# Two layers mixing attention, SSD, retention and LRU, then a gated FFN

A Trainium2 kernel in Tile, and a series of changes to it. Each change is traced through the code, then its result is given.

For each of two layers the kernel projects the transposed activations through 24 input tiles, runs latent attention, an LRU scan, chunked SSD and chunked retention, projects the joined result, and finishes with two layer norms around a gated FFN. In the projections and the attention scores the operands are split into `hi` and `lo` float32r parts, so each block of such a product is three matmuls into one PSUM bank on TensorE, while VectorE, ScalarE and GpSimd do the elementwise work. `merge` interleaves a core list of steps with filler steps, and `pending` delays each `to_x` transposition by up to `LAG = 2` token tiles. Buffers are tagged tiles: twelve `T`, four `P` and eight `H` slots, five each of `wh` and `wl`, and PSUM banks `A` (2), `O` (2) and `B` (4). Semaphores are generated from the recorded accesses, and a tile's slot is released after its last access.

## The inputs

The reference program's inputs, by name, type and shape:

~~~text
x: float32 [1, 1024, 1024]
positions: int32 [1, 1024]
w_in: float32 [2, 1024, 2964]
mla_g_q: float32 [2, 256]
mla_w_uq: float32 [2, 256, 192]
mla_g_kv: float32 [2, 128]
mla_w_ukv: float32 [2, 128, 384]
ssd_conv_w: float32 [2, 4, 768]
ssd_conv_b: float32 [2, 768]
ssd_dt_bias: float32 [2, 4]
ssd_a_log: float32 [2, 4]
ssd_d: float32 [2, 4]
ssd_norm_g: float32 [2, 256]
ret_gn_g: float32 [2, 256]
ret_gn_b: float32 [2, 256]
lru_conv_w: float32 [2, 4, 256]
lru_conv_b: float32 [2, 256]
lru_w_a: float32 [2, 4, 64, 64]
lru_b_a: float32 [2, 256]
lru_w_x: float32 [2, 4, 64, 64]
lru_b_x: float32 [2, 256]
lru_a_param: float32 [2, 256]
w_out: float32 [2, 1024, 1024]
ln1_g: float32 [2, 1024]
ln1_b: float32 [2, 1024]
w_ffn_in: float32 [2, 1024, 5632]
w_ffn_out: float32 [2, 2816, 1024]
ln2_g: float32 [2, 1024]
ln2_b: float32 [2, 1024]
~~~

## The kernel

This version passes the check below.

~~~python
import math
from contextlib import ExitStack
import numpy as np
import concourse.bass as bass
import concourse.tile as tile
from concourse import mybir
from concourse._compat import with_exitstack
F32 = mybir.dt.float32
F32R = mybir.dt.float32r
BF16 = mybir.dt.bfloat16
I32 = mybir.dt.int32
AF = mybir.ActivationFunctionType
ALU = mybir.AluOpType
AX = mybir.AxisListType
DM = 1024
S = 1024
DEPTH = 2
DFF = 2816
NF = DFF // 128
KT = DM // 128
NT = S // 128
EPS = 1e-5
ALPHA = (2.0 * DEPTH) ** 0.25
GELU_A = math.sqrt(0.044715)
GELU_C = math.sqrt(2.0 / math.pi)
LAG = 2
WO = (0, 3, 1, 2)
C_ID, C_TRI, C_NEG, C_RM, C_DQ, C_BM, C_KD, C_CD, C_SEL, C_BO, C_ROT, C_ONE, C_PI, NCON = (
    0, 128, 256, 384, 896, 1152, 1280, 1284, 1286, 1414, 1416, 1428, 1429, 1430)
P_LW, P_LB, P_BA, P_BX, P_AP, P_XW, P_XB, P_GQ, P_GKV, P_NG, P_GNG, P_GNB, P_DS, P_DTB, P_AL, NPAR = (
    0, 8, 10, 12, 14, 16, 40, 46, 48, 49, 51, 53, 55, 57, 61, 65)
IN_TILES = ["cq0", "cq1", "ckv", "krdt", "lx0", "lx1", "xs0", "xs1", "B0", "B1", "C0", "C1",
            "rk0", "rk1", "rq0", "rq1", "rv0", "rv1", "lg0", "lg1", "z0", "z1", "rg0", "rg1"]
IN_START = {"cq": 0, "ckv": 256, "z": 400, "xs": 656, "B": 912, "C": 1168,
            "rq": 1428, "rk": 1684, "rv": 1940, "rg": 2196, "lx": 2452, "lg": 2708}
def constants():
    c = np.zeros((128, NCON), np.float64)
    p = np.arange(128)
    c[:, C_ID:C_ID + 128] = np.eye(128)
    c[:, C_TRI:C_TRI + 128] = p[:, None] <= p[None, :]
    c[:, C_NEG:C_NEG + 128] = np.where(p[None, :] > p[:, None], -1e30, 0.0)
    lg = np.log1p(-(2.0 ** (-5.0 - np.arange(4)))).astype(np.float32).astype(np.float64)
    for h in range(4):
        c[:, C_RM + 128 * h:C_RM + 128 * h + 128] = np.where(
            p[None, :] >= p[:, None], 0.125 * np.exp(-lg[h] * (p[:, None] + 1.0)), 0.0)
        c[:, C_KD + h] = 0.125 * np.exp(lg[h] * (127.0 - p))
    for q in range(2):
        hh = 2 * q + p // 64
        c[:, C_DQ + 128 * q:C_DQ + 128 * q + 128] = np.exp(lg[hh][:, None] * (p[None, :] + 1.0))
        c[:, C_CD + q] = np.exp(lg[hh] * 128.0)
    c[:, C_BM:C_BM + 128] = (p[:, None] // 64) == (p[None, :] // 64)
    for r in range(32):
        for b in (32, 96):
            for a in (0, 32):
                c[a + r, C_SEL + b + r % 16] = 1.0
                c[a + r, C_SEL + b + 16 + r % 16] = 1.0
    c[:, C_BO] = p < 64
    c[:, C_BO + 1] = p >= 64
    inv16 = (10000.0 ** (-np.arange(0, 16, 2) / 16)).astype(np.float32)
    inv64 = (10000.0 ** (-np.arange(0, 64, 2) / 64)).astype(np.float32)
    half = np.float64(np.float32(np.pi / 2))
    r = p % 64
    rope = r >= 32
    cosr = rope & (r < 48)
    c[:, C_ROT] = np.where(rope, inv16[r % 8], 0.0)
    c[:, C_ROT + 1] = np.where(cosr, 0.25, 0.0)
    c[:, C_ROT + 2] = np.where(cosr, half, 0.0)
    c[:, C_ROT + 3] = np.where(rope & ~cosr & (r < 56), -1.0, 1.0)
    c[:, C_ROT + 4] = inv64[p % 32]
    c[:, C_ROT + 5] = 0.25
    c[:, C_ROT + 6] = half
    c[:, C_ROT + 7] = 1.0
    c[:, C_ROT + 8] = inv64[p % 32]
    c[:, C_ROT + 11] = np.where(r < 32, -1.0, 1.0)
    c[:, C_ONE] = 1.0
    c[:, C_PI] = math.e
    return c.astype(np.float32)
@with_exitstack
def trunk(ctx, tc, xT, xtok, pos, w_in, w_att, w_lru, w_out, w_f1, w_f2, par, ln, con, out, dbg=None, depth=DEPTH, stop=None):
    nc = tc.nc
    V, A, G, PE = nc.vector, nc.scalar, nc.gpsimd, nc.tensor
    cp = ctx.enter_context(tc.tile_pool(name="cp", bufs=1))
    xp = ctx.enter_context(tc.tile_pool(name="xp", bufs=1))
    wp = ctx.enter_context(tc.tile_pool(name="wp", bufs=1))
    tp = ctx.enter_context(tc.tile_pool(name="tp", bufs=1))
    sp = ctx.enter_context(tc.tile_pool(name="sp", bufs=2))
    pp = ctx.enter_context(tc.tile_pool(name="pp", bufs=1, space=bass.MemoryType.PSUM))
    dp = ctx.enter_context(tc.tile_pool(name="dp", bufs=1, space=bass.MemoryType.DRAM))
    def T(name, dt=F32):
        return tp.tile([128, 1024], dt, name=name, tag="T", bufs=12)
    def Pt(name, dt=F32):
        return tp.tile([128, 1024], dt, name=name, tag="P", bufs=4)
    def H(name, dt=F32):
        return tp.tile([128, 512], dt, name=name, tag="H", bufs=8)
    def small(name, n, dt=F32, bufs=1):
        return sp.tile([128, n], dt, name=name, bufs=bufs)
    def bankA():
        return pp.tile([128, 512], F32, name="pa", tag="A", bufs=2)
    def bankO():
        return pp.tile([128, 512], F32, name="po", tag="O", bufs=2)
    def bankB():
        return pp.tile([128, 512], F32, name="pb", tag="B", bufs=4)
    def tt(out, a, b, op, eng=V):
        eng.tensor_tensor(out=out, in0=a, in1=b, op=op)
    def ts(out, a, s1, s2, o0, o1, eng=V):
        if s2 is None:
            eng.tensor_scalar(out=out, in0=a, scalar1=s1, scalar2=None, op0=o0)
        else:
            eng.tensor_scalar(out=out, in0=a, scalar1=s1, scalar2=s2, op0=o0, op1=o1)
    def stt(out, a, s, b, o0, o1):
        V.scalar_tensor_tensor(out=out, in0=a, scalar=s, in1=b, op0=o0, op1=o1)
    def act(out, a, f, **k):
        A.activation(out=out, in_=a, func=f, **k)
    def bc(ap, n):
        return ap.unsqueeze(len(ap.shape)).to_broadcast(list(ap.shape) + [n])
    def bmid(ap, n):
        return ap.unsqueeze(1).to_broadcast([ap.shape[0], n] + list(ap.shape[1:]))
    def dump(name, ap, sl=None):
        if dbg is not None and name in dbg:
            d = dbg[name]
            nc.sync.dma_start(out=d if sl is None else d[sl], in_=ap)
    def mm(out, l, r, start, stop):
        PE.matmul(out=out, lhsT=l, rhs=r, start=start, stop=stop)
    cst = cp.tile([128, NCON], F32, name="cst")
    nc.scalar.dma_start(out=cst, in_=con)
    ident = cst[:, C_ID:C_ID + 128]
    tri = cst[:, C_TRI:C_TRI + 128]
    one = cst[:, C_ONE:C_ONE + 1]
    identb = cp.tile([128, 128], BF16, name="identb")
    negb = cp.tile([128, 128], BF16, name="negb")
    sel = cp.tile([128, 128], F32R, name="sel")
    V.tensor_copy(out=identb, in_=ident)
    V.tensor_copy(out=negb, in_=cst[:, C_NEG:C_NEG + 128])
    V.tensor_copy(out=sel, in_=cst[:, C_SEL:C_SEL + 128])
    mhalf = cp.tile([128, 32], F32, name="mhalf")
    V.memset(mhalf, -0.5)
    xh = xp.tile([128, KT, S], F32R, name="xh")
    xl = xp.tile([128, KT, S], F32R, name="xl")
    tab_d = dp.tile([3, 128, S], F32, name="tab_d")
    x2_d = dp.tile([NT, 128, DM], F32, name="x2_d")
    def sub_f32(out, raw, hi):
        tt(out, raw, hi.bitcast(F32), ALU.subtract)
    def load_w(src, n=1024):
        raw = wp.tile([128, 1024], F32, name="raw", tag="raw", bufs=2)
        nc.sync.dma_start(out=raw[:, :n], in_=src)
        hi = wp.tile([128, 1024], F32R, name="wh", tag="wh", bufs=5)
        lo = wp.tile([128, 1024], F32R, name="wl", tag="wl", bufs=5)
        A.copy(out=hi[:, :n], in_=raw[:, :n])
        sub_f32(lo[:, :n], raw[:, :n], hi[:, :n])
        return hi, lo
    def rstd(out, ssq, scale, eps, n):
        t = small("rst", 32)
        ts(t[:, :n], ssq, scale, eps, ALU.mult, ALU.add)
        G.tensor_tensor(out=out, in0=t[:, :n], in1=mhalf[:, :n], op=ALU.pow)
    def softplus(out, x, n):
        ax = small("spa", 32)[:, :n]
        e = small("spe", 32)[:, :n]
        r = small("spr", 32)[:, :n]
        z = small("spz", 32)[:, :n]
        q = small("spq", 32)[:, :n]
        stt(ax, x, -1.0, x, ALU.mult, ALU.max)
        ts(ax, ax, -1.0, None, ALU.mult, None)
        G.tensor_tensor(out=e, in0=cst[:, C_PI:C_PI + 1].to_broadcast([128, n]), in1=ax, op=ALU.pow)
        ts(r, e, 2.0, None, ALU.add, None)
        V.reciprocal(out=r, in_=r)
        tt(z, e, r, ALU.mult)
        tt(q, z, z, ALU.mult)
        ts(r, q, 1.0 / 17.0, None, ALU.mult, None)
        for k in (15, 13, 11, 9, 7, 5, 3):
            stt(r, r, 1.0 / k, q, ALU.add, ALU.mult)
        stt(r, r, 1.0, z, ALU.add, ALU.mult)
        ts(e, x, 0.0, None, ALU.max, None)
        stt(out, r, 2.0, e, ALU.mult, ALU.add)
    pending = []
    def flush(n=0):
        while len(pending) > n:
            pending.pop(0)()
    def product(ps, wh, wl, c):
        for k in range(KT):
            mm(ps, wh[:, k], xh[:, k, c], k == 0, False)
            mm(ps, wh[:, k], xl[:, k, c], False, False)
            mm(ps, wl[:, k], xh[:, k, c], False, k == KT - 1)
    HALF = [slice(0, 512), slice(512, 1024)]
    def fm_steps(src, evac):
        w = []
        def step(hf):
            if hf == 0:
                w.extend(x_.rearrange("p (k m) -> p k m", k=KT) for x_ in load_w(src))
            ps = bankA()
            product(ps, w[0], w[1], HALF[hf])
            evac(hf, HALF[hf], ps)
            flush()
        return [lambda: step(0), lambda: step(1)]
    def run(*lists):
        for l in lists:
            for f in l:
                f()
    def merge(core, filler):
        n, m, j = len(core), len(filler), 0
        for i, f in enumerate(core):
            f()
            while j < m and (j + 1) * n <= (i + 1) * m:
                filler[j]()
                j += 1
        run(filler[j:])
    def row(ap, c):
        return ap[:, c:c + 1]
    def rope_table(i):
        posi, posf = T("posi", I32), T("posf")
        nc.scalar.dma_start(out=posi, in_=pos)
        V.tensor_copy(out=posf, in_=posi)
        c = C_ROT + 4 * i
        ang = T("ang")
        k = T("kk")
        ts(ang, posf, cst[:, c:c + 1], None, ALU.mult, None)
        ts(k, ang, 1.0 / (2 * math.pi), cst[:, c + 1:c + 2], ALU.mult, ALU.add)
        ts(k, k, 12582912.0, None, ALU.add, None)
        ts(k, k, -12582912.0, None, ALU.add, None)
        c1 = 6.28125
        c2 = float(np.float32(np.floor((2 * math.pi - c1) * 2 ** 20) / 2 ** 20))
        c3 = float(np.float32(2 * math.pi - c1 - c2))
        for cc in (c1, c2, c3):
            stt(ang, k, -cc, ang, ALU.mult, ALU.add)
        ts(ang, ang, cst[:, c + 2:c + 3], 3.1415925, ALU.add, ALU.min)
        ts(ang, ang, -3.1415925, None, ALU.max, None)
        act(ang, ang, AF.Sin)
        ts(ang, ang, cst[:, c + 3:c + 4], None, ALU.mult, None)
        if i == 0:
            V.memset(ang[0:32], 1.0)
            V.memset(ang[64:96], 1.0)
        nc.sync.dma_start(out=tab_d[i], in_=ang)
    def load_x():
        for hf in range(2):
            for k in range(KT):
                raw = H("x0")
                (nc.sync if k % 2 else nc.scalar).dma_start(out=raw, in_=xT[k, :, HALF[hf]])
                A.copy(out=xh[:, k, HALF[hf]], in_=raw)
                sub_f32(xl[:, k, HALF[hf]], raw, xh[:, k, HALF[hf]])
    for L in range(depth):
        pr = sp.tile([128, NPAR], F32, name="pr")
        nc.scalar.dma_start(out=pr, in_=par[L])
        hp = sp.tile([128, NPAR], F32, name="hp")
        ts(hp, pr, 0.5, None, ALU.mult, None)
        it = {n: i for i, n in enumerate(IN_TILES)}
        def in_steps(n, evac):
            return fm_steps(w_in[L, it[n]], evac)
        def raw_steps(n, box, after=None, pool=Pt, half=None):
            def ev(hf, c, ps):
                if hf == 0:
                    box.append(pool("r_" + n))
                A.copy(out=box[0][:, c], in_=ps)
                if half is not None:
                    half(box[0], c)
            st = in_steps(n, ev)
            if after is None:
                return st
            def second():
                st[1]()
                after(box[0])
            return [st[0], second]
        cqh, cql, sq = [], [], []
        for i in range(2):
            h_, l_, s_ = T("cqh", F32R), T("cql", F32R), Pt("cqs")
            def ev(hf, c, ps):
                act(s_[:, c], ps, AF.Square)
                act(h_[:, c], ps, AF.Identity, scale=row(pr, P_GQ + i))
                stt(l_[:, c], ps, row(pr, P_GQ + i), h_[:, c].bitcast(F32), ALU.mult, ALU.subtract)
            st = in_steps(f"cq{i}", ev)
            if L == 0 and i == 0:
                load_x()
            run(st)
            cqh.append(h_), cql.append(l_), sq.append(s_)
        ckr, cks = T("ckr"), Pt("cks")
        def ev(hf, c, ps):
            act(cks[:, c], ps, AF.Square)
            act(ckr[:, c], ps, AF.Identity, scale=row(pr, P_GKV))
        run(in_steps("ckv", ev))
        if L == 0:
            rope_table(0)
        box = []
        run(raw_steps("krdt", box))
        krdt = box[0]
        tq = T("tq")
        nc.scalar.dma_start(out=tq, in_=tab_d[0])
        ssq = bankB()
        for t in range(NT):
            c = slice(128 * t, 128 * t + 128)
            mm(ssq[:, t:t + 1], sq[0][:, c], one, True, False)
            mm(ssq[:, t:t + 1], sq[1][:, c], one, False, True)
        for t in range(NT):
            c = slice(128 * t, 128 * t + 128)
            mm(ssq[:, 8 + t:9 + t], cks[:, c], one, True, True)
        scq = small("scq", 8)
        rkv = small("rkv", 8)
        rstd(rkv, ssq[:, 8:16], 1.0 / 128, EPS, 8)
        rstd(scq, ssq[:, 0:8], 1.0 / 256, EPS, 8)
        ts(scq, scq, 48.0 ** -0.5, None, ALU.mult, None)
        nscq = small("nscq", 8)
        ts(nscq, scq, -1.0, None, ALU.mult, None)
        lxb = [[], []]
        lx_steps = raw_steps("lx0", lxb[0]) + raw_steps("lx1", lxb[1])
        wah, wal = load_w(w_att[L])
        wqh, wql = (w[:, 0:512].rearrange("p (k m) -> p k m", k=2) for w in (wah, wal))
        wkh, wkl = wah[:, 512:1024], wal[:, 512:1024]
        qh, ql = [], []
        for p in range(2):
            h_ = wp.tile([128, 1024], F32R, name="qh", tag="wh", bufs=5)
            l_ = wp.tile([128, 1024], F32R, name="ql", tag="wl", bufs=5)
            m = slice(128 * p, 128 * p + 128)
            for c in HALF:
                ps = bankB()
                for k in range(2):
                    mm(ps, wqh[:, k, m], cqh[k][:, c], k == 0, False)
                    mm(ps, wqh[:, k, m], cql[k][:, c], False, False)
                    mm(ps, wql[:, k, m], cqh[k][:, c], False, k == 1)
                qr = H("qr")
                tt(qr, ps, tq[:, c], ALU.mult)
                A.copy(out=h_[:, c], in_=qr)
                sub_f32(l_[:, c], qr, h_[:, c])
            qh.append(h_), ql.append(l_)
        run(lx_steps[:1])
        ckh, ckl = T("ckh", F32R), T("ckl", F32R)
        for hf, c in enumerate(HALF):
            ps = bankB()
            for t in range(4):
                mm(ps[:, 128 * t:128 * t + 128], row(rkv, 4 * hf + t).to_broadcast([128, 128]), ident, True, True)
            tt(ckr[:, c], ckr[:, c], ps, ALU.mult)
            A.copy(out=ckh[:, c], in_=ckr[:, c])
            sub_f32(ckl[:, c], ckr[:, c], ckh[:, c])
        rot = T("rot", F32R)
        q32 = slice(32, 64)
        tt(krdt[q32], krdt[q32], tq[q32], ALU.mult)
        A.copy(out=rot[0:32], in_=krdt[q32])
        A.copy(out=rot[q32], in_=krdt[q32])
        sub_f32(rot[q32], krdt[q32], rot[q32])
        dps = bankB()
        for t in range(NT):
            PE.transpose(out=dps[:, 4 * t:4 * t + 4], in_=krdt[0:4, 128 * t:128 * t + 128], identity=ident[0:4, 0:4])
        dt_ = small("dt", 32)
        tt(dt_.rearrange("p (c h) -> p c h", h=4), dps[:, 0:32].rearrange("p (c h) -> p c h", h=4),
           bmid(pr[:, P_DTB:P_DTB + 4], 8), ALU.add)
        kh, kl = [], []
        for p in range(2):
            h_, l_ = T("kh", F32R), T("kl", F32R)
            m = slice(128 * p, 128 * p + 128)
            for c in HALF:
                ps = bankB()
                mm(ps, wkh[:, m], ckh[:, c], True, False)
                mm(ps, wkh[:, m], ckl[:, c], False, False)
                mm(ps, wkl[:, m], ckh[:, c], False, False)
                mm(ps, sel[0:64], rot[0:64, c], False, True)
                A.copy(out=h_[:, c], in_=ps)
                sub_f32(l_[:, c], ps, h_[:, c])
            kh.append(h_), kl.append(l_)
        vt = [T("vt"), T("vt")]
        for g in range(4):
            ps = bankB()
            for j in range(2):
                t = 2 * g + j
                c = slice(128 * t, 128 * t + 128)
                o = ps[:, 256 * j:256 * j + 256]
                mm(o, ckh[:, c], wkh[:, 256:512], True, False)
                mm(o, ckh[:, c], wkl[:, 256:512], False, False)
                mm(o, ckl[:, c], wkh[:, 256:512], False, True)
            A.copy(out=vt[g // 2][:, 512 * (g % 2):512 * (g % 2) + 512], in_=ps)
        run(lx_steps[1:2])
        ya = []
        probs, pts = {}, {}
        def att_scores(p, i, j):
            nk = i + 1
            r = slice(64 * j, 64 * j + 64)
            qc = slice(128 * i, 128 * i + 128)
            nb = (nk + 3) // 4
            mx, sm = small("mx", 2, bufs=4), small("sm", 2, bufs=4)
            sc = []
            for b in range(nb):
                n = min(512, 128 * nk - 512 * b)
                kc = slice(512 * b, 512 * b + n)
                ps = bankB()
                last = b == nb - 1
                mm(ps[:, :n], qh[p][r, qc], kh[p][r, kc], True, False)
                mm(ps[:, :n], ql[p][r, qc], kh[p][r, kc], False, False)
                mm(ps[:, :n], qh[p][r, qc], kl[p][r, kc], False, not last)
                if last:
                    mm(ps[:, n - 128:n], identb, negb, False, True)
                V.tensor_reduce(out=mx[:, b:b + 1], in_=ps[:, :n], axis=AX.X, op=ALU.max)
                sc.append((ps, n))
            if nb == 2:
                tt(mx[:, 0:1], mx[:, 0:1], mx[:, 1:2], ALU.max)
            bias = small("bias", 1, bufs=4)
            tt(bias, mx[:, 0:1], nscq[:, i:i + 1], ALU.mult)
            pr_ = []
            for b, (ps, n) in enumerate(sc):
                pb = H("pb")
                act(pb[:, :n], ps[:, :n], AF.Exp, scale=row(scq, i), bias=bias, accum_out=sm[:, b:b + 1])
                pr_.append((pb, n))
            if nb == 2:
                tt(sm[:, 0:1], sm[:, 0:1], sm[:, 1:2], ALU.add)
            rs = small("rs", 1, bufs=4)
            V.reciprocal(out=rs, in_=sm[:, 0:1])
            for pb, n in pr_:
                ts(pb[:, :n], pb[:, :n], rs, None, ALU.mult, None)
            probs[p, i, j] = pr_
        def att_transpose(p, i, j):
            tl = []
            for pb, n in probs.pop((p, i, j)):
                ps = bankO()
                for b in range(n // 128):
                    PE.transpose(out=ps[:, 128 * b:128 * b + 128], in_=pb[:, 128 * b:128 * b + 128], identity=ident)
                th = H("pt")
                if j:
                    V.tensor_copy(out=th[:, :n], in_=ps[:, :n])
                else:
                    A.copy(out=th[:, :n], in_=ps[:, :n])
                tl.append(th)
            pts[p, i, j] = tl
        def att_out(p, i):
            if i == 0:
                ya.append([wp.tile([128, 1024], F32R, name="ya", tag=g, bufs=5) for g in ("wh", "wl")])
            po = bankO()[:, 0:128]
            t2 = [pts.pop((p, i, j)) for j in range(2)]
            for b in range(i + 1):
                bc_ = slice(128 * (b % 4), 128 * (b % 4) + 128)
                v = vt[b // 4].rearrange("p (t e) -> p t e", t=4)[:, b % 4]
                for j in range(2):
                    h = 2 * p + j
                    mm(po[64 * j:64 * j + 64], v[:, 64 * h:64 * h + 64], t2[j][b // 4][:, bc_], b == 0, b == i)
            c = slice(128 * i, 128 * i + 128)
            A.copy(out=ya[p][0][:, c], in_=po)
            sub_f32(ya[p][1][:, c], po, ya[p][0][:, c])
        units = [(p, i, j) for p in range(2) for i in range(NT) for j in range(2)]
        def att_step(n):
            if n < len(units):
                att_scores(*units[n])
            if 0 <= n - 2 < len(units):
                att_transpose(*units[n - 2])
                if units[n - 2][2] == 1:
                    att_out(*units[n - 2][:2])
        att_steps = [lambda n=n: att_step(n) for n in range(len(units) + 2)]
        def conv(dst, src, wcol, bcol):
            ts(dst, src, wcol(3), bcol, ALU.mult, ALU.add)
            for s in (1, 2, 3):
                stt(dst[:, s:], src[:, :S - s], wcol(3 - s), dst[:, s:], ALU.mult, ALU.add)
        s8 = small("s8", 2)
        nap = small("nap", 2)
        yd = []
        lru = {}
        def lru_prep():
            lru["w"] = H("wlr").rearrange("p (a b) -> p a b", a=4)
            nc.scalar.dma_start(out=lru["w"], in_=w_lru[L])
            ts(nap, pr[:, P_AP:P_AP + 2], -1.0, None, ALU.mult, None)
            softplus(s8, nap, 2)
            ts(s8, s8, -4.0, None, ALU.mult, None)
        def lru_gates(i):
            u, av, iv = T("u"), T("av"), T("iv")
            conv(u, lxb[i][0], lambda k: row(pr, P_LW + 4 * i + k), row(pr, P_LB + i))
            for g, dst, b in ((0, av, P_BA), (1, iv, P_BX)):
                for c in HALF:
                    ps = bankB()
                    mm(ps, lru["w"][:, 2 * i + g], u[:, c], True, True)
                    act(dst[:, c], ps, AF.Tanh, scale=0.5, bias=row(hp, b + i))
            lru[i] = u, av, iv
        def lru_scan(i):
            u, av, iv = lru[i]
            th = T("th")
            act(th, av, AF.Tanh, scale=row(s8, i), bias=row(s8, i))
            act(av, av, AF.Exp, scale=row(s8, i), bias=row(s8, i))
            stt(iv, iv, 1.0, u, ALU.add, ALU.mult)
            act(u, av, AF.Square)
            stt(th, u, 1.0, th, ALU.add, ALU.mult)
            act(th, th, AF.Sqrt, scale=-1.0)
            tt(iv, iv, th, ALU.mult)
            V.tensor_tensor_scan(out=th, data0=av, data1=iv, initial=0.0, op0=ALU.mult, op1=ALU.add)
            yd.append(th)
        ea = small("ea", 4)
        dtv, at, acs, dte, cdec = (small(n, 32) for n in ("dtv", "at", "acs", "dte", "cdec"))
        def ssd_dt():
            G.tensor_tensor(out=ea, in0=cst[:, C_PI:C_PI + 1].to_broadcast([128, 4]), in1=pr[:, P_AL:P_AL + 4], op=ALU.pow)
            softplus(dtv, dt_, 32)
            stt(at.rearrange("p (c h) -> p c h", h=4), dtv.rearrange("p (c h) -> p c h", h=4), -1.0, bmid(ea, 8),
                ALU.mult, ALU.mult)
            ps = bankB()
            mm(ps[:, 0:32], tri, at, True, True)
            mm(ps[:, 32:64], one.to_broadcast([128, 128]), at, True, True)
            V.tensor_copy(out=acs, in_=ps[:, 0:32])
            tt(dte, ps[:, 32:64], acs, ALU.subtract)
            act(dte, dte, AF.Exp)
            act(cdec, ps[:, 32:64], AF.Exp)
            tt(dte, dte, dtv, ALU.mult)
        xbc = {}
        def xbc_steps(n):
            j = ("xs0", "xs1", "B0", "B1", "C0", "C1").index(n)
            def after(raw):
                u = T("cv")
                conv(u, raw, lambda k: row(hp, P_XW + 4 * j + k), row(hp, P_XB + j))
                act(raw, u, AF.Tanh)
                stt(u, raw, 1.0, u, ALU.add, ALU.mult)
                xbc[n] = u
            return raw_steps(n, [], after)
        filler = [lru_prep] + lx_steps[2:3] + [lambda: lru_gates(0)] + lx_steps[3:] + [lambda: lru_scan(0), lambda: lru_gates(1)]
        filler += xbc_steps("xs0") + [lambda: lru_scan(1)] + xbc_steps("xs1") + xbc_steps("B0")
        merge(att_steps, filler)
        if stop == "mla":
            return
        run([ssd_dt], xbc_steps("B1"), xbc_steps("C0"), xbc_steps("C1"))
        xs, Bf, Cf = ([xbc[n + "0"], xbc[n + "1"]] for n in ("xs", "B", "C"))
        state = [None]
        def ssd_chunk(c):
            cc = slice(128 * c, 128 * c + 128)
            d4 = slice(4 * c, 4 * c + 4)
            st = state[0]
            tr_ = bankB()
            for i in range(2):
                PE.transpose(out=tr_[:, 128 * i:128 * i + 128], in_=xs[i][:, cc], identity=ident)
                PE.transpose(out=tr_[:, 256 + 128 * i:384 + 128 * i], in_=Bf[i][:, cc], identity=ident)
            xd = H("xd")
            x4 = tr_[:, 0:256].rearrange("p (h e) -> p h e", h=4)
            tt(xd[:, 0:256].rearrange("p (h e) -> p h e", h=4), x4, bc(dtv[:, d4], 64), ALU.mult)
            tt(xd[:, 256:512].rearrange("p (h e) -> p h e", h=4), x4, bc(dte[:, d4], 64), ALU.mult)
            bg = H("bg")
            A.copy(out=bg[:, 0:256], in_=tr_[:, 256:512])
            gp = bankB()
            for g in range(2):
                mm(gp[:, 128 * g:128 * g + 128], Bf[g][:, cc], Cf[g][:, cc], True, True)
            tt(bg[:, 256:512].rearrange("p (g l) -> p g l", g=2), gp[:, 0:256].rearrange("p (g l) -> p g l", g=2),
               bmid(tri, 2), ALU.mult)
            ab = bankB()
            for h in range(4):
                mm(ab[:, 128 * h:128 * h + 128], at[:, 4 * c + h:4 * c + h + 1].to_broadcast([128, 128]), tri, True, True)
            ab4 = ab.rearrange("p (h l) -> p h l", h=4)
            E2 = sp.tile([128, 2, 128], F32, name="E2")
            act(E2[0:64], ab4[0:64, 0:4:2], AF.Exp)
            act(E2[64:128], ab4[64:128, 1:4:2], AF.Exp)
            seg = H("seg")
            tt(seg.rearrange("p (h l) -> p h l", h=4), ab4, bc(acs[:, d4], 128), ALU.subtract)
            ts(seg, seg, 0.0, None, ALU.min, None)
            act(seg, seg, AF.Exp)
            s4 = seg.rearrange("p (g r l) -> p g r l", g=2, r=2)
            gm = bg[:, 256:512].rearrange("p (g l) -> p g l", g=2).unsqueeze(2).to_broadcast([128, 2, 2, 128])
            tt(s4, s4, gm, ALU.mult)
            yp = bankB()
            for p in range(2):
                for j in range(2):
                    h = 2 * p + j
                    mm(yp[64 * j:64 * j + 64, 128 * p:128 * p + 128], xd[:, 64 * h:64 * h + 64],
                       seg[:, 128 * h:128 * h + 128], True, True)
            for p in range(2):
                stt(xs[p][:, cc], xs[p][:, cc], row(pr, P_DS + p), yp[:, 128 * p:128 * p + 128], ALU.mult, ALU.add)
            if st is not None:
                for p in range(2):
                    mm(yp[:, 256 + 128 * p:384 + 128 * p], st[:, 128 * p:128 * p + 128], Cf[p][:, cc], True, True)
                tt(E2, E2, yp[:, 256:512].rearrange("p (g l) -> p g l", g=2), ALU.mult)
                for p in range(2):
                    tt(xs[p][:, cc], xs[p][:, cc], E2[:, p], ALU.add)
            if c < NT - 1:
                dsp = bankB()
                for p in range(2):
                    mm(dsp[:, 128 * p:128 * p + 128], bg[:, 128 * p:128 * p + 128], xd[:, 256 + 128 * p:384 + 128 * p], True, True)
                sn = sp.tile([128, 256], F32, name="st", tag="st")
                if st is None:
                    V.tensor_copy(out=sn, in_=dsp[:, 0:256])
                else:
                    s3 = sn.rearrange("p (h e) -> p h e", h=4)
                    tt(s3, st.rearrange("p (h e) -> p h e", h=4), bc(cdec[:, d4], 64), ALU.mult)
                    tt(sn, sn, dsp[:, 0:256], ALU.add)
                state[0] = sn
        rope_cs = []
        rqk, rvb = {}, [[], []]
        def ret_tables():
            if L == 0:
                rope_table(1)
                rope_table(2)
            for i in (1, 2):
                t_ = T("cs")
                nc.scalar.dma_start(out=t_, in_=tab_d[i])
                rope_cs.append(t_)
        def ret_steps(n, i):
            def rot_half(r, c):
                cosT, sinT = rope_cs
                sw = H("sw")
                for b in range(4):
                    nc.scalar.dma_start(out=sw[32 * b:32 * b + 32], in_=r[32 * (b ^ 1):32 * (b ^ 1) + 32, c])
                tt(r[:, c], r[:, c], cosT[:, c], ALU.mult)
                tt(sw, sw, sinT[:, c], ALU.mult, G)
                tt(r[:, c], r[:, c], sw, ALU.add)
                if n == "rq":
                    r3 = r[:, c].rearrange("p (c l) -> p c l", c=4)
                    tt(r3, r3, bmid(cst[:, C_DQ + 128 * i:C_DQ + 128 * i + 128], 4), ALU.mult)
                rqk[n, i] = r
            return raw_steps(f"{n}{i}", [], None, Pt, rot_half)
        merge([lambda c=c: ssd_chunk(c) for c in range(NT)],
              [ret_tables] + ret_steps("rk", 0) + ret_steps("rk", 1) + ret_steps("rq", 0) + ret_steps("rq", 1)
              + raw_steps("rv0", rvb[0], None, T) + raw_steps("rv1", rvb[1], None, T))
        yb = xs
        if stop == "ssd":
            return
        rk, rq, rv = [rqk["rk", 0], rqk["rk", 1]], [rqk["rq", 0], rqk["rq", 1]], [rvb[0][0], rvb[1][0]]
        yc = [T("yc"), T("yc")]
        rstate = [None]
        def ret_chunk(c):
            rst_ = rstate[0]
            cc = slice(128 * c, 128 * c + 128)
            tr_ = bankB()
            for i in range(2):
                PE.transpose(out=tr_[:, 128 * i:128 * i + 128], in_=rk[i][:, cc], identity=ident)
                PE.transpose(out=tr_[:, 256 + 128 * i:384 + 128 * i], in_=rv[i][:, cc], identity=ident)
            kv = H("kv")
            tt(kv[:, 0:256].rearrange("p (h e) -> p h e", h=4), tr_[:, 0:256].rearrange("p (h e) -> p h e", h=4),
               bc(cst[:, C_KD:C_KD + 4], 64), ALU.mult)
            mu = small("mu", 4, bufs=2)
            v4 = tr_[:, 256:512].rearrange("p (h e) -> p h e", h=4)
            V.tensor_reduce(out=mu, in_=v4, axis=AX.X, op=ALU.add)
            stt(kv[:, 256:512].rearrange("p (h e) -> p h e", h=4), bc(mu, 64), -1.0 / 64, v4, ALU.mult, ALU.add)
            pt = H("rp")
            p4 = pt.rearrange("p (h l) -> p h l", h=4)
            rm4 = cst[:, C_RM:C_RM + 512].rearrange("p (h l) -> p h l", h=4)
            for j in range(2):
                sc = bankB()
                rr = slice(64 * j, 64 * j + 64)
                for p in range(2):
                    mm(sc[:, 128 * p:128 * p + 128], rk[p][rr, cc], rq[p][rr, cc], True, True)
                tt(p4[:, j:4:2], sc[:, 0:256].rearrange("p (h l) -> p h l", h=2), rm4[:, j:4:2], ALU.mult)
            op = bankB()
            for p in range(2):
                pc = slice(128 * p, 128 * p + 128)
                if rst_ is not None:
                    mm(op[:, pc], rst_[:, pc], rq[p][:, cc], True, False)
                for j in range(2):
                    h = 2 * p + j
                    mm(op[64 * j:64 * j + 64, pc], kv[:, 256 + 64 * h:320 + 64 * h], pt[:, 128 * h:128 * h + 128],
                       rst_ is None, True)
                if c < NT - 1:
                    mm(op[:, 256 + 128 * p:384 + 128 * p], kv[:, pc], kv[:, 256 + 128 * p:384 + 128 * p], True, True)
            for p in range(2):
                A.copy(out=yc[p][:, cc], in_=op[:, 128 * p:128 * p + 128])
            if c < NT - 1:
                sn = sp.tile([128, 256], F32, name="rst", tag="st")
                s3 = sn.rearrange("p (g e) -> p g e", g=2)
                tt(s3, op[:, 256:512].rearrange("p (g e) -> p g e", g=2), bmid(cst[:, C_BM:C_BM + 128], 2), ALU.mult)
                if rst_ is not None:
                    for p in range(2):
                        pc = slice(128 * p, 128 * p + 128)
                        stt(sn[:, pc], rst_[:, pc], row(cst, C_CD + p), sn[:, pc], ALU.mult, ALU.add)
                rstate[0] = sn
        def ret_norm():
            ssq = bankB()
            for p in range(2):
                sq_ = T("rsq")
                act(sq_, yc[p], AF.Square)
                for t in range(NT):
                    mm(ssq[:, 4 * t + 2 * p:4 * t + 2 * p + 2], sq_[:, 128 * t:128 * t + 128], cst[:, C_BO:C_BO + 2], True, True)
            rr_ = small("rrs", 32)
            rstd(rr_, ssq[:, 0:32], 1.0 / 64, EPS, 32)
            for p in range(2):
                for hf, c in enumerate(HALF):
                    ps = bankB()
                    for t in range(4):
                        o = 4 * (4 * hf + t) + 2 * p
                        for j in range(2):
                            mm(ps[64 * j:64 * j + 64, 128 * t:128 * t + 128], row(rr_, o + j).to_broadcast([128, 64]), ident, True, True)
                    tt(yc[p][:, c], yc[p][:, c], ps, ALU.mult)
                ts(yc[p], yc[p], row(hp, P_GNG + p), row(hp, P_GNB + p), ALU.mult, ALU.add)
        def lg_steps(i):
            def after(g):
                q = T("gq")
                act(q, g, AF.Square, scale=GELU_A)
                stt(q, q, 1.0, g, ALU.add, ALU.mult)
                act(q, q, AF.Tanh, scale=GELU_C)
                stt(q, q, 1.0, g, ALU.add, ALU.mult)
                tt(yd[i], yd[i], q, ALU.mult)
            return raw_steps(f"lg{i}", [], after, T)
        zs = []
        def z_steps(i):
            def after(g):
                act(g_ := T("zq"), g, AF.Tanh, scale=0.5)
                stt(g_, g_, 1.0, g, ALU.add, ALU.mult)
                tt(yb[i], yb[i], g_, ALU.mult)
                act(g_, yb[i], AF.Square)
                zs.append(g_)
            return raw_steps(f"z{i}", [], after, T)
        def z_norm():
            ssq = bankB()
            for t in range(NT):
                c = slice(128 * t, 128 * t + 128)
                mm(ssq[:, t:t + 1], zs[0][:, c], one, True, False)
                mm(ssq[:, t:t + 1], zs[1][:, c], one, False, True)
            rb = small("rb", 8)
            rstd(rb, ssq[:, 0:8], 1.0 / 256, 4.0 * EPS, 8)
            for hf, c in enumerate(HALF):
                ps = bankB()
                for t in range(4):
                    mm(ps[:, 128 * t:128 * t + 128], row(rb, 4 * hf + t).to_broadcast([128, 128]), ident, True, True)
                for p in range(2):
                    tt(yb[p][:, c], yb[p][:, c], ps, ALU.mult)
        def rg_steps(i):
            def after(g):
                q = T("rgq")
                act(q, g, AF.Tanh, scale=0.5)
                stt(g, q, 1.0, g, ALU.add, ALU.mult)
                rgs.append(g)
            return raw_steps(f"rg{i}", [], after, T)
        rgs = []
        merge([lambda c=c: ret_chunk(c) for c in range(NT)],
              z_steps(0) + z_steps(1) + [z_norm] + lg_steps(0) + lg_steps(1))
        run(rg_steps(0), [ret_norm], rg_steps(1))
        for i in range(2):
            tt(yc[i], yc[i], rgs[i], ALU.mult)
        for c in HALF:
            for k in (0, 1):
                A.copy(out=xh[:, k, c], in_=ya[k][0][:, c])
                V.tensor_copy(out=xl[:, k, c], in_=ya[k][1][:, c])
            for k in (0, 1):
                act(xh[:, 6 + k, c], yd[k][:, c], AF.Identity, scale=0.25)
                stt(xl[:, 6 + k, c], yd[k][:, c], 0.25, xh[:, 6 + k, c].bitcast(F32), ALU.mult, ALU.subtract)
            for k in (0, 1):
                act(xh[:, 2 + k, c], yb[k][:, c], AF.Identity, scale=row(pr, P_NG + k))
                stt(xl[:, 2 + k, c], yb[k][:, c], row(pr, P_NG + k), xh[:, 2 + k, c].bitcast(F32), ALU.mult, ALU.subtract)
            for k in (0, 1):
                A.copy(out=xh[:, 4 + k, c], in_=yc[k][:, c])
                sub_f32(xl[:, 4 + k, c], yc[k][:, c], xh[:, 4 + k, c])
        for k in range(8):
            dump("y", xh[:, k].bitcast(F32), k)
        acc = []
        for t in range(NT):
            a_ = T("acc")
            nc.scalar.dma_start(out=a_, in_=xtok[t] if L == 0 else x2_d[t])
            acc.append(a_)
        def ln_load(j):
            r = []
            for k in range(2):
                for i in range(2):
                    h_ = H("lnp")
                    nc.scalar.dma_start(out=h_, in_=ln[L, 2 * j + k, :, 512 * i:512 * i + 512])
                    r.append(h_)
            return r[0:2], r[2:4]
        def layer_norm(t, gb):
            a_ = acc[t]
            stt_ = sp.tile([128, 2, 6], F32, name="bst")
            for i in range(2):
                V.bn_stats(out=stt_[:, i], in_=a_[:, 512 * i:512 * i + 512])
            mv = small("mv", 2, bufs=2)
            V.bn_aggr(out=mv, in_=stt_)
            rs = small("lrs", 1, bufs=2)
            rstd(rs, mv[:, 1:2], 1.0, EPS, 1)
            nm = small("lnm", 1, bufs=2)
            stt(nm, mv[:, 0:1], -1.0, rs, ALU.mult, ALU.mult)
            act(a_, a_, AF.Identity, scale=rs, bias=nm)
            for i in range(2):
                h_ = a_[:, HALF[i]]
                tt(h_, h_, gb[0][i], ALU.mult, G)
                tt(h_, h_, gb[1][i], ALU.add)
        def to_x(t):
            c = slice(128 * t, 128 * t + 128)
            for i in range(2):
                ps = bankB()
                for j in range(4):
                    PE.transpose(out=ps[:, 128 * j:128 * j + 128], in_=acc[t][:, 512 * i + 128 * j:512 * i + 128 * j + 128], identity=ident)
                p4 = ps.rearrange("p (k l) -> p k l", k=4)
                A.copy(out=xh[:, 4 * i:4 * i + 4, c], in_=p4)
                sub_f32(xl[:, 4 * i:4 * i + 4, c], p4, xh[:, 4 * i:4 * i + 4, c])
        gb = ln_load(0)
        for ch in range(2):
            wo = [load_w(w_out[L, ch, k]) for k in range(4)]
            oc = HALF[ch]
            for t in range(NT):
                c = slice(128 * t, 128 * t + 128)
                ps = bankO()
                for k in (0, 1, 6, 7, 2, 3, 4, 5):
                    wh, wl = (w.rearrange("p (k n) -> p k n", k=2)[:, k % 2] for w in wo[WO.index(k // 2)])
                    mm(ps, xh[:, k, c], wh, k == 0, False)
                    mm(ps, xl[:, k, c], wh, False, False)
                    mm(ps, xh[:, k, c], wl, False, k == 5)
                stt(acc[t][:, oc], acc[t][:, oc], ALPHA, ps, ALU.mult, ALU.add)
                if ch == 1:
                    layer_norm(t, gb)
                    dump("x1", acc[t], t)
                    pending.append(lambda t=t: to_x(t))
                    flush(LAG)
        if stop == "ln1":
            flush()
            return
        def f_tile(f):
            wg = [w.rearrange("p (k m) -> p k m", k=KT) for w in load_w(w_f1[L, 2 * f])]
            wu = [w.rearrange("p (k m) -> p k m", k=KT) for w in load_w(w_f1[L, 2 * f + 1])]
            hh, hl = T("hh", F32R), Pt("hl", F32R)
            for c in HALF:
                pg, pu = bankA(), bankB()
                product(pg, wg[0], wg[1], c)
                product(pu, wu[0], wu[1], c)
                flush()
                g_ = H("fg")
                act(g_, pg, AF.Silu)
                tt(g_, g_, pu, ALU.mult)
                A.copy(out=hh[:, c], in_=g_)
                sub_f32(hl[:, c], g_, hh[:, c])
            return hh, hl
        def ffn_out(fs, hs, first, after=None):
            ws = [load_w(w_f2[L, f]) for f in fs]
            for t in range(NT):
                c = slice(128 * t, 128 * t + 128)
                for oc in HALF:
                    ps = bankO()
                    for j, ((hh, hl), (wh, wl)) in enumerate(zip(hs, ws)):
                        mm(ps, hh[:, c], wh[:, oc], j == 0, False)
                        mm(ps, hl[:, c], wh[:, oc], False, False)
                        mm(ps, hh[:, c], wl[:, oc], False, j == len(fs) - 1)
                    if first:
                        stt(acc[t][:, oc], acc[t][:, oc], ALPHA, ps, ALU.mult, ALU.add)
                    else:
                        tt(acc[t][:, oc], acc[t][:, oc], ps, ALU.add)
                if after is not None:
                    after(t)
        sizes = [3] * 6 + [4]
        starts = [int(v) for v in np.cumsum([0] + sizes)]
        order = []
        for n, s in enumerate(sizes):
            fs = list(range(starts[n], starts[n] + s))
            order += [("f", f) for f in (fs if n == 0 else fs[1:])]
            if n + 1 < len(sizes):
                order.append(("f", starts[n + 1]))
            order.append(("o", n, fs))
        hs = {}
        for o in order:
            if o[0] == "f":
                hs[o[1]] = f_tile(o[1])
                continue
            n, fs = o[1], o[2]
            final = n == len(sizes) - 1
            if final:
                gb = ln_load(1)
            def after(t):
                layer_norm(t, gb)
                if L + 1 < depth:
                    nc.scalar.dma_start(out=x2_d[t], in_=acc[t])
                    pending.append(lambda to_x=to_x, t=t: to_x(t))
                    flush(LAG)
                else:
                    nc.scalar.dma_start(out=out[t], in_=acc[t])
            ffn_out(fs, [hs[f] for f in fs], n == 0, after if final else None)
def layout(i):
    f = {k: np.asarray(v) for k, v in i.items()}
    d = {}
    x = f["x"][0]
    d["xT"] = np.ascontiguousarray(x.T).reshape(KT, 128, S)
    d["xtok"] = np.ascontiguousarray(x).reshape(NT, 128, DM)
    d["pos"] = np.ascontiguousarray(np.broadcast_to(f["positions"][0][None, :], (128, S)))
    w = f["w_in"]
    tiles = []
    for n in IN_TILES:
        if n == "krdt":
            t = np.zeros((DEPTH, DM, 128), w.dtype)
            t[:, :, 0:4] = w[:, :, 1424:1428]
            t[:, :, 32:48] = w[:, :, 384:400]
            t[:, :, 48:56] = w[:, :, 392:400]
            t[:, :, 56:64] = w[:, :, 384:392]
        else:
            base = n.rstrip("01")
            o = IN_START[base] + 128 * (int(n[-1]) if n[-1] in "01" else 0)
            t = w[:, :, o:o + 128]
        tiles.append(t.reshape(DEPTH, KT, 128, 128).transpose(0, 2, 1, 3))
    d["w_in"] = np.stack(tiles, 1).reshape(DEPTH, len(IN_TILES), 128, 1024)
    q = f["mla_w_uq"].reshape(DEPTH, 256, 4, 48)
    q = np.concatenate([q, q[..., 40:48], q[..., 32:40]], -1).reshape(DEPTH, 2, 128, 256)
    kv = f["mla_w_ukv"].reshape(DEPTH, 128, 4, 96)
    kn = np.concatenate([kv[..., :32], np.zeros_like(kv[..., :32])], -1).reshape(DEPTH, 128, 256)
    d["w_att"] = np.concatenate([q[:, 0], q[:, 1], kn, kv[..., 32:].reshape(DEPTH, 128, 256)], -1)
    lw = np.zeros((DEPTH, 128, 4, 128), w.dtype)
    for i in range(2):
        for g, nm in ((0, "lru_w_a"), (1, "lru_w_x")):
            for b in range(2):
                lw[:, 64 * b:64 * b + 64, 2 * i + g, 64 * b:64 * b + 64] = f[nm][:, 2 * i + b]
    d["w_lru"] = lw
    d["w_out"] = f["w_out"].reshape(DEPTH, 4, 2, 128, 2, 512).transpose(0, 4, 1, 3, 2, 5).reshape(DEPTH, 2, 4, 128, 1024)[:, :, list(WO)]
    w1 = f["w_ffn_in"].reshape(DEPTH, KT, 128, 2, NF, 128)
    d["w_f1"] = w1.transpose(0, 4, 3, 2, 1, 5).reshape(DEPTH, 2 * NF, 128, 1024)
    d["w_f2"] = f["w_ffn_out"].reshape(DEPTH, NF, 128, DM)
    par = np.zeros((DEPTH, 128, NPAR), np.float32)
    def cols(a, n):
        return a.reshape(DEPTH, n, 128).transpose(0, 2, 1)
    for k in range(4):
        par[:, :, [P_LW + k, P_LW + 4 + k]] = cols(f["lru_conv_w"][:, k], 2)
        par[:, :, [P_XW + 4 * j + k for j in range(6)]] = cols(f["ssd_conv_w"][:, k], 6)
    for o, nm, n in ((P_LB, "lru_conv_b", 2), (P_BA, "lru_b_a", 2), (P_BX, "lru_b_x", 2), (P_AP, "lru_a_param", 2),
                     (P_XB, "ssd_conv_b", 6), (P_GQ, "mla_g_q", 2), (P_GKV, "mla_g_kv", 1), (P_NG, "ssd_norm_g", 2),
                     (P_GNG, "ret_gn_g", 2), (P_GNB, "ret_gn_b", 2)):
        par[:, :, o:o + n] = cols(f[nm], n)
    par[:, :, P_DS:P_DS + 2] = cols(np.repeat(f["ssd_d"], 64, axis=1), 2)
    par[:, :, P_DTB:P_DTB + 4] = f["ssd_dt_bias"][:, None, :]
    par[:, :, P_AL:P_AL + 4] = f["ssd_a_log"][:, None, :]
    d["par"] = par
    ln = np.stack([f["ln1_g"], f["ln1_b"], f["ln2_g"], f["ln2_b"]], 1)
    d["ln"] = np.broadcast_to(ln[:, :, None, :], (DEPTH, 4, 128, DM))
    d["con"] = constants()
    return {k: np.ascontiguousarray(v) for k, v in d.items()}
def kernel(**inputs):
    import concourse.bacc as _bacc
    from concourse.bass_utils import run_bass_kernel_spmd as _run
    arrays = layout(inputs)
    nc = _bacc.Bacc("TRN2", target_bir_lowering=False, num_devices=1)
    aps = {k: nc.dram_tensor("in_" + k, a.shape, mybir.dt.from_np(a.dtype), kind="ExternalInput").ap()
           for k, a in arrays.items()}
    out = nc.dram_tensor("out_x", (NT, 128, DM), F32, kind="ExternalOutput").ap()
    with tile.TileContext(nc) as tc:
        trunk(tc, out=out, **aps)
    r = _run(nc, [{"in_" + k: a for k, a in arrays.items()}], core_ids=[0])
    return np.asarray(r.results[0]["out_x"]).reshape(1, S, DM)
~~~

## The check

Each version is built for the chip and then run in the instruction-level simulator with its race detector on. The run must end, and the outputs must be finite and agree with the reference within bounds. A version can fail by a data race (a PSUM bank conflict among them), a semaphore race, a deadlock, NaN or inf, wrong values, a read of memory that it has not written, or a refusal by the build. The simulator fills memory that was never written with NaN and refuses most reads of bytes that still belong to an earlier tile. Tile gives a tile its slot at its first write; tiles of one tag take their slots in the order in which the code first writes them, while other ready work may be reordered; a deadlock over slots is found when the kernel is built.

## Change 1, to the kernel above

~~~diff
--- before.py
+++ after.py
@@ -149,9 +149,18 @@
         sub_f32(lo[:, :n], raw[:, :n], hi[:, :n])
         return hi, lo
     def rstd(out, ssq, scale, eps, n):
-        t = small("rst", 32)
-        ts(t[:, :n], ssq, scale, eps, ALU.mult, ALU.add)
-        G.tensor_tensor(out=out, in0=t[:, :n], in1=mhalf[:, :n], op=ALU.pow)
+        t = small("rst", 32)[:, :n]
+        ts(t, ssq, scale, eps, ALU.mult, ALU.add)
+        if n <= 8:
+            G.tensor_tensor(out=out, in0=t, in1=mhalf[:, :n], op=ALU.pow)
+            return
+        q = small("rsq", 32)[:, :n]
+        ts(out.bitcast(I32), t.bitcast(I32), 1, None, ALU.logical_shift_right, None)
+        ts(out.bitcast(I32), out.bitcast(I32), -1, 0x5F3759DF, ALU.mult, ALU.add)
+        for _ in range(3):
+            tt(q, out, out, ALU.mult)
+            stt(q, q, -0.5, t, ALU.mult, ALU.mult)
+            stt(out, q, 1.5, out, ALU.add, ALU.mult)
     def softplus(out, x, n):
         ax = small("spa", 32)[:, :n]
         e = small("spe", 32)[:, :n]
@@ -183,14 +192,15 @@
     HALF = [slice(0, 512), slice(512, 1024)]
     def fm_steps(src, evac):
         w = []
+        def load():
+            w.extend(x_.rearrange("p (k m) -> p k m", k=KT) for x_ in load_w(src))
         def step(hf):
-            if hf == 0:
-                w.extend(x_.rearrange("p (k m) -> p k m", k=KT) for x_ in load_w(src))
+            if not w:
+                load()
             ps = bankA()
             product(ps, w[0], w[1], HALF[hf])
             evac(hf, HALF[hf], ps)
-            flush()
-        return [lambda: step(0), lambda: step(1)]
+        return [lambda: step(0), lambda: step(1), load]
     def run(*lists):
         for l in lists:
             for f in l:
~~~

The change gives rstd a shift-and-Newton path for n above 8, and makes fm_steps return a third entry, load, with the flush() call removed from step. Two things are to be checked: whether every to_x left in pending by one layer runs before the next layer's product reads its columns of xh and xl, and whether the slices of lx_steps still run each step in its intended place.

`flush(LAG)` with `LAG = 2` leaves two closures when layer 0's last `ffn_out` ends: `to_x(6)` and `to_x(7)`, the writers of columns 768:1024 of `xh` and `xl`. Apart from the one under `stop == "ln1"`, the calls that remain stand in `f_tile` and after `layer_norm`, and in layer 1 every input product precedes them. There `product(ps, w[0], w[1], HALF[hf])` with `hf = 1` reads columns 512:1024. Columns 768:1024 still hold layer 0's first-norm output, so 256 of 1024 tokens are projected from stale activations.

A second fault follows. At `ch == 1`, `t = 0`, `pending` holds three entries and the old `to_x(6)` is popped. It reads the rebound `acc` and overwrites columns 768:896, which the projection of `t = 6` still needs. The input products are already wrong by then.

`lx_steps` now has six entries. `[:1]` and `[1:2]` are lx0's steps. `[2:3]` is lx0's `load`, which loads the weights again and appends them to `w` behind `w[0]` and `w[1]`, where no step reads them. `[3:]` runs both lx1 steps between `lru_gates(0)` and `lru_gates(1)`. That order holds; the values are lost at `pending`.

Verdict: it gives wrong values.

Result: the version gave wrong values.

~~~text
output 0 (1, 1024, 1024): relative error 4.216e-01 (under 2e-2 is asked for); farthest at (0, 877, 983): 1.0131195783615112 for -3.720290422439575
~~~

## Change 2, to the kernel above

~~~diff
--- before.py
+++ after.py
@@ -698,10 +698,10 @@
                 act(q, g, AF.Tanh, scale=0.5)
                 stt(g, q, 1.0, g, ALU.add, ALU.mult)
                 rgs.append(g)
-            return raw_steps(f"rg{i}", [], after, T)
+            return raw_steps(f"rg{i}", [], after)
         rgs = []
         merge([lambda c=c: ret_chunk(c) for c in range(NT)],
-              z_steps(0) + z_steps(1) + [z_norm] + lg_steps(0) + lg_steps(1))
+              z_steps(0) + z_steps(1) + lg_steps(0) + [z_norm] + lg_steps(1))
         run(rg_steps(0), [ret_norm], rg_steps(1))
         for i in range(2):
             tt(yc[i], yc[i], rgs[i], ALU.mult)
~~~

The change moves the raw rg tiles from tag T to tag P and runs lg_steps(0) ahead of z_norm. Two things are to be checked: whether the twelve T slots hold both zs tiles, the lg0 tiles and everything else live when lg_steps(0) precedes z_norm, and whether the P slots the rg tiles need are released by rk and rq without waiting on rg.

When `r_z0` is first written, tag `T` holds two `yd`, two `xs`, two `rv` and two `yc` tiles, which is eight. The `B`, `C` and `cs` tiles had their last reads in the preceding merge. Each raw z tile is last read by `stt(g_, g_, 1.0, g, ALU.add, ALU.mult)`, so z0 leaves one `zq`, z1 peaks at eleven tiles, and ten stay. `r_lg0` is the eleventh and `gq` the twelfth, and both end inside `lg_steps(0)`. `z_norm` comes next and releases the two `zq`. Twelve slots hold the peak.

Tag `P` holds `r_rk0`, `r_rk1`, `r_rq0` and `r_rq1` until `ret_chunk(7)`. All eight chunks stand before `rg_steps(0)`, and each takes `bankB`, `H` and `sp` tiles and writes `yc`. With nine fillers, `z_norm` falls between `ret_chunk(6)` and `ret_chunk(7)`. Its `ssq` matmuls read `zs`, made from raw z tiles in `T`, so tag `B` advances without an rg tile. Four `P` slots then come free. The rg tiles take two, held until `tt(yc[i], yc[i], rgs[i], ALU.mult)`.

Verdict: it passes the check.

Result: the version passed the check.

## Change 3, on top of change 2

~~~diff
--- before.py
+++ after.py
@@ -205,14 +205,17 @@
         run(filler[j:])
     def row(ap, c):
         return ap[:, c:c + 1]
+    posf = []
     def rope_table(i):
-        posi, posf = T("posi", I32), T("posf")
-        nc.scalar.dma_start(out=posi, in_=pos)
-        V.tensor_copy(out=posf, in_=posi)
+        if not posf:
+            posi = T("posi", I32)
+            nc.scalar.dma_start(out=posi, in_=pos)
+            posf.append(T("posf"))
+            V.tensor_copy(out=posf[0], in_=posi)
         c = C_ROT + 4 * i
         ang = T("ang")
         k = T("kk")
-        ts(ang, posf, cst[:, c:c + 1], None, ALU.mult, None)
+        ts(ang, posf[0], cst[:, c:c + 1], None, ALU.mult, None)
         ts(k, ang, 1.0 / (2 * math.pi), cst[:, c + 1:c + 2], ALU.mult, ALU.add)
         ts(k, k, 12582912.0, None, ALU.add, None)
         ts(k, k, -12582912.0, None, ALU.add, None)
@@ -244,13 +247,11 @@
         it = {n: i for i, n in enumerate(IN_TILES)}
         def in_steps(n, evac):
             return fm_steps(w_in[L, it[n]], evac)
-        def raw_steps(n, box, after=None, pool=Pt, half=None):
+        def raw_steps(n, box, after=None):
             def ev(hf, c, ps):
                 if hf == 0:
-                    box.append(pool("r_" + n))
+                    box.append(Pt("r_" + n))
                 A.copy(out=box[0][:, c], in_=ps)
-                if half is not None:
-                    half(box[0], c)
             st = in_steps(n, ev)
             if after is None:
                 return st
@@ -416,7 +417,7 @@
             pts[p, i, j] = tl
         def att_out(p, i):
             if i == 0:
-                ya.append([wp.tile([128, 1024], F32R, name="ya", tag=g, bufs=5) for g in ("wh", "wl")])
+                ya.append((T("yah", F32R), T("yal", F32R)))
             po = bankO()[:, 0:128]
             t2 = [pts.pop((p, i, j)) for j in range(2)]
             for b in range(i + 1):
@@ -574,23 +575,24 @@
                 t_ = T("cs")
                 nc.scalar.dma_start(out=t_, in_=tab_d[i])
                 rope_cs.append(t_)
-        def ret_steps(n, i):
-            def rot_half(r, c):
+        def ret_steps(n, i, tag):
+            def after(raw):
                 cosT, sinT = rope_cs
-                sw = H("sw")
+                sw = Pt("sw")
                 for b in range(4):
-                    nc.scalar.dma_start(out=sw[32 * b:32 * b + 32], in_=r[32 * (b ^ 1):32 * (b ^ 1) + 32, c])
-                tt(r[:, c], r[:, c], cosT[:, c], ALU.mult)
-                tt(sw, sw, sinT[:, c], ALU.mult, G)
-                tt(r[:, c], r[:, c], sw, ALU.add)
+                    nc.scalar.dma_start(out=sw[32 * b:32 * b + 32], in_=raw[32 * (b ^ 1):32 * (b ^ 1) + 32])
+                r = wp.tile([128, 1024], F32, name="rr", tag=tag, bufs=5)
+                tt(r, raw, cosT, ALU.mult)
+                tt(sw, sw, sinT, ALU.mult, G)
+                tt(r, r, sw, ALU.add)
                 if n == "rq":
-                    r3 = r[:, c].rearrange("p (c l) -> p c l", c=4)
-                    tt(r3, r3, bmid(cst[:, C_DQ + 128 * i:C_DQ + 128 * i + 128], 4), ALU.mult)
+                    r3 = r.rearrange("p (c l) -> p c l", c=8)
+                    tt(r3, r3, bmid(cst[:, C_DQ + 128 * i:C_DQ + 128 * i + 128], 8), ALU.mult)
                 rqk[n, i] = r
-            return raw_steps(f"{n}{i}", [], None, Pt, rot_half)
+            return raw_steps(f"{n}{i}", [], after)
         merge([lambda c=c: ssd_chunk(c) for c in range(NT)],
-              [ret_tables] + ret_steps("rk", 0) + ret_steps("rk", 1) + ret_steps("rq", 0) + ret_steps("rq", 1)
-              + raw_steps("rv0", rvb[0], None, T) + raw_steps("rv1", rvb[1], None, T))
+              [ret_tables] + ret_steps("rk", 0, "wh") + ret_steps("rk", 1, "wh") + ret_steps("rq", 0, "wl") + ret_steps("rq", 1, "wl")
+              + raw_steps("rv0", rvb[0]) + raw_steps("rv1", rvb[1]))
         yb = xs
         if stop == "ssd":
             return
@@ -668,7 +670,7 @@
                 act(q, q, AF.Tanh, scale=GELU_C)
                 stt(q, q, 1.0, g, ALU.add, ALU.mult)
                 tt(yd[i], yd[i], q, ALU.mult)
-            return raw_steps(f"lg{i}", [], after, T)
+            return raw_steps(f"lg{i}", [], after)
         zs = []
         def z_steps(i):
             def after(g):
@@ -677,7 +679,7 @@
                 tt(yb[i], yb[i], g_, ALU.mult)
                 act(g_, yb[i], AF.Square)
                 zs.append(g_)
-            return raw_steps(f"z{i}", [], after, T)
+            return raw_steps(f"z{i}", [], after)
         def z_norm():
             ssq = bankB()
             for t in range(NT):
@@ -701,14 +703,11 @@
             return raw_steps(f"rg{i}", [], after)
         rgs = []
         merge([lambda c=c: ret_chunk(c) for c in range(NT)],
-              z_steps(0) + z_steps(1) + lg_steps(0) + [z_norm] + lg_steps(1))
+              z_steps(0) + z_steps(1) + [z_norm] + lg_steps(0) + lg_steps(1))
         run(rg_steps(0), [ret_norm], rg_steps(1))
         for i in range(2):
             tt(yc[i], yc[i], rgs[i], ALU.mult)
         for c in HALF:
-            for k in (0, 1):
-                A.copy(out=xh[:, k, c], in_=ya[k][0][:, c])
-                V.tensor_copy(out=xl[:, k, c], in_=ya[k][1][:, c])
             for k in (0, 1):
                 act(xh[:, 6 + k, c], yd[k][:, c], AF.Identity, scale=0.25)
                 stt(xl[:, 6 + k, c], yd[k][:, c], 0.25, xh[:, 6 + k, c].bitcast(F32), ALU.mult, ALU.subtract)
@@ -718,8 +717,10 @@
             for k in (0, 1):
                 A.copy(out=xh[:, 4 + k, c], in_=yc[k][:, c])
                 sub_f32(xl[:, 4 + k, c], yc[k][:, c], xh[:, 4 + k, c])
+        yhl = {k: (xh[:, k], xl[:, k]) for k in range(2, 8)}
+        yhl[0], yhl[1] = ya[0], ya[1]
         for k in range(8):
-            dump("y", xh[:, k].bitcast(F32), k)
+            dump("y", yhl[k][0].bitcast(F32), k)
         acc = []
         for t in range(NT):
             a_ = T("acc")
@@ -767,9 +768,10 @@
                 ps = bankO()
                 for k in (0, 1, 6, 7, 2, 3, 4, 5):
                     wh, wl = (w.rearrange("p (k n) -> p k n", k=2)[:, k % 2] for w in wo[WO.index(k // 2)])
-                    mm(ps, xh[:, k, c], wh, k == 0, False)
-                    mm(ps, xl[:, k, c], wh, False, False)
-                    mm(ps, xh[:, k, c], wl, False, k == 5)
+                    yh_, yl_ = yhl[k]
+                    mm(ps, yh_[:, c], wh, k == 0, False)
+                    mm(ps, yl_[:, c], wh, False, False)
+                    mm(ps, yh_[:, c], wl, False, k == 5)
                 stt(acc[t][:, oc], acc[t][:, oc], ALPHA, ps, ALU.mult, ALU.add)
                 if ch == 1:
                     layer_norm(t, gb)
~~~

The change keeps posf for all three rope_table calls, puts ya in tag T and reads it directly in the output projection, and moves the rotated, rv, lg and z tiles between tags. Two things are to be checked: whether the twelve T slots cover posf, yah, yal, yd and the xbc tiles when live together, and whether wh and wl keep slots for load_w beside the rr tiles.

`merge` pairs 34 attention steps with 13 fillers, so `lru_scan(0)` and `lru_gates(1)` run after steps 13 and 15, and `att_out(1, 0)` runs in step 19. At that point `T` holds `posf`, kept for `ret_tables`; `kh` and `kl` of `p = 1`; two `vt`; `yah` and `yal` of `p = 0`; the first `yd`; and `u`, `av`, `iv` of `lru_gates(1)`. That is eleven. The second `yah` is the twelfth, and the second `yal` needs a thirteenth.

No holder can leave. `posf` waits for `rope_table(1)` and `rope_table(2)`, and `u`, `av`, `iv` wait for `lru_scan(1)`; their `ang`, `kk` and `th` are first written after `yal`. `kh`, `kl` and `vt` wait for the rest of attention. There `att_out(1, 0)` and `att_out(1, 1)` each hold a `bankO` until `sub_f32` writes `yal`, so both `O` slots are taken and the next `att_transpose` stops. The `ya` and `yd` tiles are read by the output stage.

Tags `wh` and `wl` each hold two `rr` and keep three slots for `load_w`. The build deadlocks on `T`.

Verdict: it deadlocks.

Result: the version deadlocked.

~~~text
DeadlockException: Deadlock detected!
Tile s8_9558 (needed by I-9640, InstTensorScalarPtr from kernel.py::111) is waiting for a slot of tag 's8' (without tag= or offset=, a tile's tag is its name) of pool 'sp' (bufs=1); all of that tag's slots are held by s8_679.
Tile yal_1484 (needed by I-1489, InstTensorTensor from kernel.py::104) is waiting for a slot of tag 'T' of pool 'tp' (bufs=12); all of that tag's slots are held by av_1317, iv_1318, kh_603, kl_604, posf_351, th_1214, u_1316, vt_619, vt_620, yah_1483, yah_782, yal_783.
Tile po_1585 (needed by I-1586, InstMatmult from kernel.py::410) is waiting for a slot of tag 'O' of pool 'pp' (bufs=2); all of that tag's slots are held by po_1485, po_1563.
[cut]
~~~

## Change 4, to the kernel above

~~~diff
--- before.py
+++ after.py
@@ -677,7 +677,7 @@
                 tt(yb[i], yb[i], g_, ALU.mult)
                 act(g_, yb[i], AF.Square)
                 zs.append(g_)
-            return raw_steps(f"z{i}", [], after, T)
+            return raw_steps(f"z{i}", [], after)
         def z_norm():
             ssq = bankB()
             for t in range(NT):
~~~

The change takes the raw tiles of z_steps from tag P, with four slots, in place of tag T. Two things are to be checked: whether a P slot comes free for r_z0 and r_z1 while rk and rq are still read by ret_chunk, and whether the bankB tiles of z_norm can be first written in code order without holding back those of the later ret_chunk calls.

Tag `P` has four slots, and the SSD merge fills them with `r_rk0`, `r_rk1`, `r_rq0` and `r_rq1`. `ret_chunk` reads all four in every chunk up to `ret_chunk(7)`. The merge of eight chunks with nine fillers places the first step of `z_steps(0)` after `ret_chunk(0)`, so `r_z0` must wait for `ret_chunk(7)`. Its two halves keep both `bankA` slots meanwhile.

In the same merge `z_norm` is the fifth filler and stands between `ret_chunk(4)` and `ret_chunk(5)`. Its `ssq = bankB()` is first written by `mm(ssq[:, t:t + 1], zs[0][:, c], one, True, False)`, which needs `zs[0]`. `zs[0]` is computed from `r_z0`. Tiles of tag `B` are first written in code order, so `tr_` of `ret_chunk(5)` cannot be written ahead of `ssq`, even though its own operands are ready.

The circle is closed: `r_z0` waits for a `P` slot, the slot waits for `ret_chunk(7)`, that chunk waits behind `ssq`, and `ssq` waits for `r_z0`. The build deadlocks.

Verdict: it deadlocks.

Result: the version deadlocked.

~~~text
DeadlockException: Deadlock detected!
Tile r_z0_3255 (needed by I-3256, InstTensorCopy from kernel.py::251) is waiting for a slot of tag 'P' of pool 'tp' (bufs=4); all of that tag's slots are held by r_rk0_2537, r_rk1_2657, r_rq0_2777, r_rq1_2899.
Tile wh_3751 (needed by I-3753, InstTensorCopy from kernel.py::148) is waiting for a slot of tag 'wh' (without tag= or offset=, a tile's tag is its name) of pool 'wp' (bufs=5); all of that tag's slots are held by wh_3358, wh_3559, wh_3686, ya_1483, ya_782.
Tile pa_3362 (needed by I-3363, InstMatmult from kernel.py::123) is waiting for a slot of tag 'A' of pool 'pp' (bufs=2); all of that tag's slots are held by pa_3230, pa_3291.
[cut]
~~~

## Change 5, to the kernel above

~~~diff
--- before.py
+++ after.py
@@ -574,23 +574,24 @@
                 t_ = T("cs")
                 nc.scalar.dma_start(out=t_, in_=tab_d[i])
                 rope_cs.append(t_)
-        def ret_steps(n, i):
-            def rot_half(r, c):
+        def ret_steps(n, i, tag):
+            def after(raw):
                 cosT, sinT = rope_cs
-                sw = H("sw")
+                sw = Pt("sw")
                 for b in range(4):
-                    nc.scalar.dma_start(out=sw[32 * b:32 * b + 32], in_=r[32 * (b ^ 1):32 * (b ^ 1) + 32, c])
-                tt(r[:, c], r[:, c], cosT[:, c], ALU.mult)
-                tt(sw, sw, sinT[:, c], ALU.mult, G)
-                tt(r[:, c], r[:, c], sw, ALU.add)
+                    nc.scalar.dma_start(out=sw[32 * b:32 * b + 32], in_=raw[32 * (b ^ 1):32 * (b ^ 1) + 32])
+                r = wp.tile([128, 1024], F32, name="rr", tag=tag, bufs=5)
+                tt(r, raw, cosT, ALU.mult)
+                tt(sw, sw, sinT, ALU.mult, G)
+                tt(r, r, sw, ALU.add)
                 if n == "rq":
-                    r3 = r[:, c].rearrange("p (c l) -> p c l", c=4)
-                    tt(r3, r3, bmid(cst[:, C_DQ + 128 * i:C_DQ + 128 * i + 128], 4), ALU.mult)
+                    r3 = r.rearrange("p (c l) -> p c l", c=8)
+                    tt(r3, r3, bmid(cst[:, C_DQ + 128 * i:C_DQ + 128 * i + 128], 8), ALU.mult)
                 rqk[n, i] = r
-            return raw_steps(f"{n}{i}", [], None, Pt, rot_half)
+            return raw_steps(f"{n}{i}", [], after)
         merge([lambda c=c: ssd_chunk(c) for c in range(NT)],
-              [ret_tables] + ret_steps("rk", 0) + ret_steps("rk", 1) + ret_steps("rq", 0) + ret_steps("rq", 1)
-              + raw_steps("rv0", rvb[0], None, T) + raw_steps("rv1", rvb[1], None, T))
+              [ret_tables] + ret_steps("rk", 0, "wh") + ret_steps("rk", 1, "wh") + ret_steps("rq", 0, "wl") + ret_steps("rq", 1, "wl")
+              + raw_steps("rv0", rvb[0]) + raw_steps("rv1", rvb[1]))
         yb = xs
         if stop == "ssd":
             return
@@ -668,7 +669,7 @@
                 act(q, q, AF.Tanh, scale=GELU_C)
                 stt(q, q, 1.0, g, ALU.add, ALU.mult)
                 tt(yd[i], yd[i], q, ALU.mult)
-            return raw_steps(f"lg{i}", [], after, T)
+            return raw_steps(f"lg{i}", [], after)
         zs = []
         def z_steps(i):
             def after(g):
~~~

The change rotates rk and rq over whole rows into rr tiles under tags wh and wl, and takes sw, rv and the raw lg tiles from tag P. Two things are to be checked: whether the five slots each of wh and wl hold ya, the rr tiles and the pairs of load_w, and whether the four P slots serve raw, sw, rv and lg in their order of first write.

Tags `wh` and `wl` have five slots each, and during the SSD merge `ya` holds two of each. `rr` of rk0 and rk1 adds two in `wh`; `rr` of rq0 and rq1 adds two in `wl`. Each tag keeps a fifth slot, which passes from one `load_w` to the next. Each `rr` is first written in `after`, behind both products of its own step, so the weight pair is released by matmuls that already precede it. Later pairs wait for the preceding product and, by code order within the tag, for the first write of the preceding `rr`, whose operands stand earlier in the code. The `rr` tiles end with `ret_chunk(7)`, before `wo` needs four pairs.

In `P` the first writes run raw, `sw`, raw, `sw` for rk0, rk1, rq0 and rq1. A raw tile ends with its four DMAs and `tt(r, raw, cosT, ALU.mult)`, and `sw` ends with `tt(r, r, sw, ALU.add)`; both precede the next step's raw tile. Then `r_rv0` and `r_rv1` take two slots until `ret_chunk(7)`. The remaining two serve `r_lg0` and `r_lg1`, each finished inside its own `after`. Raw z tiles stay in `T`, so `z_norm` holds back no chunk through `P`.

Verdict: it passes the check.

Result: the version passed the check.
